# A change to a kernel

A Trainium2 kernel in raw Bass. Each change is traced through the code before it is run; then its result is given, and at the end why.

## The inputs

From the reference program:

~~~python
D_MODEL = 1024
BATCH = 1
SEQ = 512
DEPTH = 1
M_HEADS = 4
M_HEAD_DIM = 128
M_WIDTH = M_HEADS * M_HEAD_DIM
CONV_W = 4
CHUNK = 128
A_HEADS = 8
A_HEAD_DIM = 64
A_WIDTH = A_HEADS * A_HEAD_DIM
DIL_PATTERNS = ((128, 1), (512, 4), (2048, 16))
N_BUCKETS = 32
MAX_DISTANCE = 2048
MIX_WIDTH = M_WIDTH + A_WIDTH
IN_SIZES = (M_WIDTH, M_WIDTH, M_WIDTH, M_HEADS, M_HEADS, A_WIDTH, A_WIDTH, A_WIDTH)
IN_COLS = 3 * M_WIDTH + 2 * M_HEADS + 3 * A_WIDTH
PEER_HEADS = 8
N_KEYS = 128
N_EXPERTS = N_KEYS * N_KEYS
PEER_QDIM = 256
PEER_TOPK = 16
PEER_BLOCK = 128
EPS = 1e-6
DEPTH_2 = 2
CTX_LEN = 256
GRID_W = 64
N_MIXERS = 3
HEAD_DIM = 64
N_HEADS = D_MODEL // HEAD_DIM
N_KV_HEADS = max(1, N_HEADS // 4)
NA_WIN_H = 8
NA_WIN_W = 16
NA_QCOLS = 16
NA_KCOLS = NA_QCOLS + NA_WIN_W
SWA_RADIUS = 128
Q_BLOCK = 128
ROPE_THETA = 10000.0
D_FF = ((8 * D_MODEL // 3 + 127) // 128) * 128
CONV_W_2 = 3
RMS_EPS = 1e-6
NEG_INF = -1e30
N_LAYERS_NA = (DEPTH_2 + N_MIXERS - 1) // N_MIXERS
def setup_inputs(seed=0):
    out = dict(first_inputs(seed))
    for name, value in second_inputs(seed + 1).items():
        if name != "x":
            out[name + "_2"] = value
    return out
def setup_inputs(seed=0):
    import zlib
    import numpy as np
    out = dict(_drawn_inputs(seed))
    spreads = {}
    factors = {'norm1_g': 3.17,
     'conv_b': 4.444,
     'ig_b': 64.0,
     'mh_norm_g': 7.935,
     'skip_m': 8.0,
     'qn_g': 8.0,
     'kn_g': 8.0,
     'norm2_g': 8.0,
     'w_query': 4.022,
     'sub_keys1': 4.097,
     'sub_keys2': 4.085,
     'expert_u': 4.453,
     'expert_v': 4.028,
     'g_attn_2': 8.0,
     'g_ffn_2': 7.183,
     'na_g_q_2': 8.0,
     'na_g_k_2': 8.0,
     'na_rpb_2': 6.71,
     'swa_g_q_2': 8.0,
     'swa_g_k_2': 21.662,
     'swa_sink_2': 8.0,
     'ffn_conv_b_2': 7.74}
    for name, (base, spread) in spreads.items():
        noise = np.random.default_rng([zlib.crc32(name.encode()), seed]).standard_normal(out[name].shape)
        drawn = base * np.exp(spread * noise) if base else spread * noise
        out[name] = jnp.asarray(drawn.astype(out[name].dtype))
    for name, factor in factors.items():
        out[name] = (out[name] * factor).astype(out[name].dtype)
    return out
~~~

## The kernel

This version passes the check below. Parts that the changes do not touch are left out, as marked.

~~~python
import numpy as np
import concourse.bass as bass
from concourse import mybir
F32 = mybir.dt.float32
U32 = mybir.dt.uint32
FR = mybir.dt.float32r
ALU = mybir.AluOpType
ACT = mybir.ActivationFunctionType
AX_X = mybir.AxisListType.X
P = 128
BANK = 512
D = 1024
KD = D // P
SEQ = 512
CTX = 256
TOK = SEQ + CTX
TILES = SEQ // P
ALL_TILES = TOK // P
# ... lines 19 to 25 left out
HEAD = 64
N_BUCKETS = 32
PEER_HEADS = 8
TOPK = 16
N_KEYS = 128
PICKS = PEER_HEADS * TOPK
NA_HEADS = 16
KV_HEADS = 4
GRID_W = 64
ROWS = SEQ // GRID_W
RPB_H = 15
# ... lines 37 to 42 left out
PARAM_SIZES = dict(
    norm1_g=KD, conv_w=4 * M_HEADS, conv_b=M_HEADS, mh_g=M_HEADS, skip=M_HEADS, qn_g=4, kn_g=4, norm2_g=KD,
    gate_b=2 * M_HEADS, g_attn=LAYERS * KD, g_ffn=LAYERS * KD, b_mod=LAYERS * MODS,
    na_gq=1, na_gk=1, swa_gq=1, swa_gk=1, sink=NA_HEADS,
# ... lines 47 to 59 left out
PICKS_AT = 8560
H_HIGH = 10240
BIG = H_HIGH + KD * TOK
H_LOW = 47064
FREE = BIG + 3 * KD * TOK
class Chain:
    def __init__(self, sem):
        self.sem, self.n = sem, 0
# ... lines 68 to 74 left out
class Signal:
    def __init__(self, sem):
        self.sem, self.base = sem, 0
    def at(self, n):
        return n + self.base
class Core:
    def __init__(self, nc):
# ... lines 82 to 103 left out
    def sem(self, name):
        return self.nc.alloc_semaphore(name)
# ... lines 106 to 109 left out
    def par(self, name, i=0, n=1):
        return self.params[:, bass.ds(i + PARAMS[name][0], n)]
# ... lines 112 to 114 left out
PIECES = ((0, SEQ), (SEQ, CTX))
class Loads:
    def __init__(self, k, t):
        self.k, self.t = k, t
        self.x_in = [k.shared(f"chunk_in{c}") for c in range(KD)]
        self.tables_in, self.context_in = k.sem("tables_in"), k.sem("context_in")
# ... lines 121 to 126 left out
    def context(self, act):
        act.dma_start(self.k.xT[:, :, SEQ:TOK], self.t["ctxT"]).then_inc(self.context_in, 16)
class Squares:
    def __init__(self, k, pieces, at=PICKS_AT, buffers=None, direct=1):
        k.names += 1
        self.k, self.nc, self.pieces, self.width, self.direct = k, k.nc, pieces, sum(n for _, n in pieces), direct
        n = buffers or (2 if self.width <= SEQ else 1)
        self.acc = k.place(f"squares_sum{k.names}", at, self.width)
        self.sq = [k.place(f"squares{k.names}_{i}", at + (i + 1) * self.width, self.width) for i in range(n)]
        assert buffers or at != PICKS_AT or PICKS_AT + (n + 1) * self.width <= H_HIGH
        self.squared, self.added, self.sum_ready = (k.shared(s) for s in ("squares_squared", "squares_added", "norm_sum_ready"))
# ... lines 138 to 157 left out
    def count(self):
        for s, n in ((self.squared, KD), (self.added, KD - 1 - self.direct)):
            s.base += n
# ... lines 161 to 164 left out
class Ahead:
    def __init__(self, k, w, k_chunks, raw_at, split_at, parts=1, left=None, last=False):
# ... lines 167 to 176 left out
        self.loaded = [k.shared(f"ahead_in{r}") for r in range(self.n)]
# ... lines 178 to 181 left out
    def load(self, sp, split=0):
        for r in range(self.n):
            if self.left:
                sp.wait_ge(self.k.w_low.sem, split - self.left[r])
            source = self.w[r // self.parts].rearrange("p (k n) -> p k n", n=P)[:, r % self.parts * self.kp:(r % self.parts + 1) * self.kp, :]
            sp.dma_start(self.raw[r][:, :, :], source).then_inc(self.loaded[r].sem, 16)
    def round(self, act, r):
        act.wait_ge(self.loaded[r].sem, self.at[0][r] + 16)
# ... lines 190 to 196 left out
def product(k, block, w, n_chunks, k_chunks, pieces, high, low, at, epilogue, scalar=None, full=None, norm=None, parts=1,
# ... lines 198 to 217 left out
    def _(sp):
        if norm and norm.loads:
            norm.loads.x(sp)
        def load(it, r):
            sp.wait_ge(k.w_low.sem, k.w_low.at(it * RING + (r + 1)))
            source = w[it * per + r // parts].rearrange("p (k n) -> p k n", n=P)[:, r % parts * kp:(r % parts + 1) * kp, :]
            sp.dma_start(raw[r % n_raw][:, :, :], source).then_inc(k.weights_in[r % n_raw].sem, 16)
# ... lines 225 to 407 left out
class Modulation:
    def __init__(self, k, t, jobs, cond_at, at, small_at=None):
        small_at = at + MOD_RING * D if small_at is None else small_at
        self.k, self.nc, self.jobs, self.w, self.c = k, k.nc, jobs, t["w_mod"], t["cond"]
        k.names += 1
        self.cond = k.place(f"mod_cond{k.names}", cond_at, 2, D)
        self.ring = [k.place(f"mod_w{k.names}_{r}", at + r * D, D) for r in range(MOD_RING)]
        self.products = k.place(f"mod_products{k.names}", small_at, D, dtype=mybir.dt.bfloat16)
        self.sums = k.place(f"mod_sums{k.names}", small_at + D // 2, len(jobs), 2)
        self.w_in = [k.shared(f"mod_w_in{r}") for r in range(MOD_RING)]
        self.cond_in, self.cond_ready, self.used = (k.shared("mod_" + x) for x in ("cond_in", "cond_ready", "used"))
    def block(self, i, it, r):
        first, step, _ = self.jobs[i]
        return it * (RING * step) + (first + r * step)
    def load(self, sp, it, r):
        n = len(self.jobs)
        for i in range(n):
            j = r * n + i
            sp.wait_ge(self.used.sem, self.used.at(it * (RING * n) + (j + 1)))
            sp.dma_start(self.ring[j % MOD_RING][:, :], self.w[self.block(i, it, r)]).then_inc(self.w_in[j % MOD_RING].sem, 16)
    def load_cond(self, act):
        act.dma_start(self.cond[:, :, :], self.c.rearrange("p (c d) -> p c d", d=D)).then_inc(self.cond_in.sem, 16)
    def scalar(self, act):
        act.wait_ge(self.cond_in.sem, self.cond_in.at(16))
        self.nc.scalar.activation(self.cond[:, :, :], self.cond[:, :, :], ACT.Silu).then_inc(self.cond_ready.sem, 1)
    def free_ring(self, dve):
        dve.sem_inc(self.used.sem, MOD_RING)
    def vector_first(self, dve):
        dve.wait_ge(self.cond_ready.sem, self.cond_ready.at(1))
    def vector(self, dve, it, r):
        k, nc, n = self.k, self.nc, len(self.jobs)
        for i, (_, _, conds) in enumerate(self.jobs):
# ... lines 440 to 451 left out
    def count(self, passes):
        n = len(self.jobs)
        for s in self.w_in:
            s.base += 16 * n * passes
        self.used.base += RING * n * passes + MOD_RING
        self.cond_in.base += 16
        self.cond_ready.base += 1
# ... lines 459 to 464 left out
class Norm:
    def __init__(self, k, pieces, gain, shift=None, first=None, loads=None, v_context=None):
        self.k, self.nc, self.pieces, self.gain, self.shift, self.first = k, k.nc, pieces, gain, shift, first
        self.loads, self.v_context = loads, v_context
        k.names += 1
        self.width = sum(n for _, n in pieces)
        self.sq = k.place(f"norm_sq{k.names}", BIG, KD, TOK)
        self.h = k.place(f"norm_h{k.names}", BIG, KD, TOK)
        self.v, self.y, self.u = (k.place(f"norm_{x}{k.names}", BIG + (KD + i) * TOK, TOK) for i, x in enumerate("vyu"))
        self.sq_ready, self.pair_ready, self.sum_ready, self.v_ready, self.y_ready, self.h_ready = (
            k.shared(f"norm_{x}") for x in ("sq_ready", "pair_ready", "sum_ready", "v_ready", "y_ready", "h_ready"))
# ... lines 476 to 487 left out
    def scalar(self, act):
        k, nc = self.k, self.nc
        for c in range(KD):
            act.wait_ge(self.h_ready.sem, self.h_ready.at(c + 1))
            for i, (t0, n) in enumerate(self.pieces):
                h, high = self.h[:, c, t0:t0 + n], k.h_high[:, c, t0:t0 + n]
                if self.shift is None:
                    ins = nc.scalar.activation(high, h, ACT.Copy)
                else:
                    ins = nc.scalar.activation(high, h, ACT.Identity, bias=self.shift(i, c))
            ins.then_inc(k.x_high.sem, 1)
    def tensor(self, pe):
        k = self.k
        if not self.loads:
            return
        pe.wait_ge(self.loads.tables_in, 32)
        for c in range(0, KD, 2):
            pe.wait_ge(self.pair_ready.sem, self.pair_ready.at(c // 2 + 1))
            for i, (t0, n) in enumerate(self.pieces):
                mm = self.nc.tensor.matmul(k.psum[:, i, 0:n], k.const("ones"), self.sq[:, c, t0:t0 + n], start=(c == 0), stop=(c == KD - 2))
        mm.then_inc(self.sum_ready.sem, 1)
# ... lines 509 to 544 left out
    def count(self):
        if self.loads:
            for s, n in [(self.sq_ready, KD), (self.pair_ready, KD // 2)] + [(s, 16) for s in self.loads.x_in]:
                s.base += n
        for s, n in ((self.sum_ready, 1), (self.v_ready, 1), (self.y_ready, 1), (self.h_ready, KD)):
            s.base += n
def stage_rows(k, w, n_blocks, width, tiles, out, at, beside=(), n_banks=8):
# ... lines 552 to 623 left out
class First:
    def __init__(self, k):
        self.pT = k.place("projT", BIG, 16, SEQ)
        self.vm = k.place("vm", 24576, CHUNKS, BANK)
        self.va = k.place("va", 26624, CHUNKS, BANK)
        self.gates = k.place("gates", 28672, CHUNKS, 2 * M_HEADS)
        self.cT = k.place("convT", 28800, M_HEADS, SEQ)
        self.w_qk = k.place("w_qk", 30848, 2, M_HEADS, P)
        self.qT = k.place("m_qT", 31872, M_HEADS, SEQ)
        self.kT = k.place("m_kT", 33920, M_HEADS, SEQ)
        self.k_rows = k.place("m_k_rows", 35968, CHUNKS, M_HEADS, P)
        self.mixT = k.place("mixT", H_HIGH, KD, SEQ)
# ... lines 636 to 639 left out
        k.sem(s) for s in ("w_qk_in", "conv_done", "c_ready", "qk_summed", "qk_taken", "k_rows_summed"))
# ... lines 641 to 685 left out
def stage_mlstm(k, t, f, table):
# ... lines 687 to 715 left out
    with nc.Block() as block:
# ... lines 717 to 721 left out
        def _(dve):
# ... lines 723 to 745 left out
            for n in range(CHUNKS):
# ... lines 747 to 751 left out
                last = nc.vector.tensor_tensor(line[0:1, 3, s], line[0:1, 4, s], m_new, ALU.subtract)
# ... lines 753 to 817 left out
            for h in range(M_HEADS):
                dve.wait_ge(h_turned, h + 1)
                c = f.cT[:, h, :]
                V(dve, nc.vector.tensor_scalar(c, c, k.par("skip", h), None, ALU.mult))
                V(dve, nc.vector.scalar_tensor_tensor(c, ps[:, h, :], k.par("mh_g", h), c, ALU.mult, ALU.add))
# ... lines 823 to 879 left out
                        mm = nc.tensor.matmul(ps[:, 6 + h // 2, o], f.qT[:, h, n * P:(n + 1) * P], state[:, n - 1, h, :], start=True, stop=True)
                mm.then_inc(num_summed, 1)
            pe.wait_ge(h_ready, 1)
            for h in range(M_HEADS):
                for n in range(CHUNKS):
                    mm = nc.tensor.transpose(ps[:, h, n * P:(n + 1) * P], num[:, n * M_HEADS + h, 0:P], k.const("ident"))
                mm.then_inc(h_turned, 1)
# ... lines 887 to 899 stand in the diff
        self.v, self.u = (k.place(f"{name}_{x}", work_at + i * w, w) for i, x in enumerate("vu"))
        self.rows = self.nc.dram_tensor(f"{name}_factors", (P, w), F32)
        self.squared_act, self.squared_dve, self.summed, self.mean_ready, self.y_ready, self.y_done, self.y_out, self.scaled = (
            k.shared("head_norm_" + s) for s in ("squared", "y_split", "summed", "v_ready", "y_ready", "y_rounded", "spread_loaded", "scaled"))
        self.spread_in = [k.shared(f"chunk_in{i}") for i in range(n_slots)]
    def squared(self, j):
        x, pieces, _ = self.jobs[j]
        w = sum(n for _, n in pieces)
        return self.slots[j % GROUP][:, 0:w], x[:, 0:w]
    def gpsimd(self, pool):
        pass
    def sync(self, sp, s):
# ... lines 912 to 927 stand in the diff
            sp.wait_ge(self.scaled.sem, self.scaled.at(j - self.n_slots + 1))
        w = sum(n for _, n in self.jobs[j][1])
        for half in range(2):
            row = HEADS_AT_ONCE * (j % GROUP) + 2 * (j // GROUP) + half
            sp.dma_start(self.slots[j % self.n_slots][half * HEAD:(half + 1) * HEAD, 0:w], bass.AP(self.rows, row * self.width, [[0, HEAD], [1, w]])
                         ).then_inc(self.spread_in[j % self.n_slots].sem, 16)
    def scalar(self, act, s):
        nc = self.nc
        g = s // self.period
        if s == 0:
            nc.scalar.preload_act_table_set("natural_log_exp_and_others")
        if s % self.period == 0 and g < self.groups:
# ... lines 940 to 944 left out
        if s == self.groups * self.period:
# ... lines 946 to 948 left out
    def tensor(self, pe, s):
        g = (s - self.sum_after) // self.period
        if s < self.sum_after or (s - self.sum_after) % self.period or g >= self.groups:
# ... lines 952 to 954 left out
        heads = self.k.const("heads")[:, HEADS_AT_ONCE - 2 - 2 * g:2 * HEADS_AT_ONCE - 2 - 2 * g]
        for i, (t0, n) in enumerate(self.pieces):
            for t in range(GROUP):
                mm = self.nc.tensor.matmul(self.k.psum[HEADS_AT_ONCE * t:HEADS_AT_ONCE * (t + 1), 6 + i, 0:n], heads, self.slots[t][:, t0:t0 + n],
                                           start=(g == 0), stop=(g == self.groups - 1))
        mm.then_inc(self.summed.sem, 1)
    def vector(self, dve, s):
        nc = self.nc
        if s == 0:
            negate_scale(self.k, dve, self.queries)
        g = s // self.period
        if s % self.period == 0 and g < self.groups:
# ... lines 967 to 971 left out
        if s == self.mean_at:
            dve.wait_ge(self.summed.sem, self.summed.at(self.groups))
            for i, (t0, n) in enumerate(self.pieces):
                ins = nc.vector.tensor_scalar(self.v[:, t0:t0 + n], self.k.psum[:, 6 + i, 0:n], 1.0 / HEAD, EPS, ALU.mult, ALU.add)
            ins.then_inc(self.mean_ready.sem, 1)
        if s == self.factor_at:
# ... lines 978 to 980 left out
        if s >= self.scale_at:
            first = (s - self.scale_at) * self.per_step
            for j in range(first, min(first + self.per_step, self.n)):
                x, pieces, gain = self.jobs[j]
                w = sum(n for _, n in pieces)
                slot = self.spread_in[j % self.n_slots]
                dve.wait_ge(slot.sem, slot.at(32 * (j // self.n_slots + 1)))
                nc.vector.scalar_tensor_tensor(x[:, 0:w], x[:, 0:w], gain, self.slots[j % self.n_slots][:, 0:w], ALU.mult, ALU.mult).then_inc(self.scaled.sem, 1)
    def count(self):
        for s, n in ((self.squared_act, self.n // 2), (self.squared_dve, self.n // 2), (self.summed, self.groups), (self.mean_ready, 1), (self.y_ready, 1),
                     (self.y_done, 1), (self.y_out, 16), (self.scaled, self.n)):
            s.base += n
        for i, s in enumerate(self.spread_in):
            s.base += 32 * len(range(i, self.n, self.n_slots))
def stage_head_norm(k, t, name, jobs, at, small_at, table=None, queries=None):
    nc = k.nc
    H = HEADS_AT_ONCE
    n_jobs = len(jobs)
    n_sq = 2
    sq = k.place(f"{name}_sq", at, n_sq, TOK)
    spread = k.place(f"{name}_spread", at + n_sq * TOK, H // 2, P, dtype=FR, rows=H)
    v, y, u = (k.place(f"{name}_{x}", at + n_sq * TOK + H // 2 * P + i * TOK, TOK, rows=H) for i, x in enumerate(("v", "y", "u")))
    spread_in = k.place(f"{name}_spread_in", at + n_sq * TOK + H // 2 * P, H // 2, P, rows=H)
    y_high, y_low = (k.place(f"{name}_y_{x}", small_at + i * TOK, TOK, dtype=FR, rows=H) for i, x in enumerate(("high", "low")))
    counts = dict(spread_loaded=16, spread_ready=1, squared=n_jobs, summed=n_jobs, v_ready=1, y_ready=1, y_split=1, y_rounded=1, y_spread=n_jobs, scaled=n_jobs)
    sig = {x: k.shared("head_norm_" + x) for x in counts}
    wait = lambda eng, x, n: eng.wait_ge(sig[x].sem, sig[x].at(n))
    widest = max(jobs, key=lambda job: len(job[1]))[1]
    width = sum(n for _, n in widest)
    sum_of = lambda j: k.const("heads")[:, H - 2 - 2 * j:2 * H - 2 - 2 * j]
    bank = lambda j, i, n: k.psum[:, 2 + 2 * (j % 3) + i, 0:n]
    with k.nc.Block() as block:
        @block.sync
        def _(sp):
            sp.dma_start(spread_in[:, :, :], t["spread"].rearrange("h (j p) -> h j p", p=P)).then_inc(sig["spread_loaded"].sem, 16)
            if table:
                table.load(sp)
        @block.scalar
        def _(act):
            for j, (x, pieces, _) in enumerate(jobs):
# ... lines 1021 to 1024 left out
                if j == n_jobs // 2:
                    wait(act, "spread_loaded", 16)
                    nc.scalar.activation(spread[:, :, :], spread_in[:, :, :], ACT.Copy).then_inc(sig["spread_ready"].sem, 1)
# ... lines 1028 to 1032 left out
        if table:
            @block.gpsimd
            def _(pool):
                table.gpsimd(pool)
        @block.tensor
        def _(pe):
# ... lines 1039 to 1048 left out
            for j, (_, pieces, _) in enumerate(jobs):
                if j >= 3:
                    wait(pe, "scaled", j - 2)
                for i, (t0, n) in enumerate(pieces):
                    nc.tensor.matmul(bank(j, i, n), spread[:, j, :], y_high[:, t0:t0 + n], start=True, stop=False)
                    mm = nc.tensor.matmul(bank(j, i, n), spread[:, j, :], y_low[:, t0:t0 + n], start=False, stop=True)
                mm.then_inc(sig["y_spread"].sem, 1)
        @block.vector
        def _(dve):
            negate_scale(k, dve, queries)
            if table:
                table.vector_first(dve)
            wait(dve, "summed", n_jobs)
            wait(dve, "spread_ready", 1)
            for i, (t0, n) in enumerate(widest):
                ins = nc.vector.tensor_scalar(v[:, t0:t0 + n], k.psum[0:H, i, 0:n], 1.0 / HEAD, EPS, ALU.mult, ALU.add)
# ... lines 1065 to 1070 left out
            for j, (x, pieces, gain) in enumerate(jobs):
# ... lines 1072 to 1076 left out
            if table:
                table.vector_last(dve)
    counts["y_split"] = 2
    for x, n in counts.items():
        sig[x].base += n
class DilatedTable:
    LENGTH = SEQ + P
    def __init__(self, k, t, tab, at):
        self.k, self.nc, self.t, self.tab = k, k.nc, t, tab
        z = self.LENGTH
        self.rel = k.place("rel_bias", at, DIL_HEADS, rows=N_BUCKETS + 1)
        self.hot = k.place("bucket_hot", at + DIL_HEADS, z, rows=N_BUCKETS + 1)
        self.line = k.place("bias_line", at + DIL_HEADS + z, z, rows=DIL_HEADS)
        self.lines = k.place("bias_lines", at + DIL_HEADS + 2 * z, DIL_HEADS, z)
        self.tables_in, self.rel_ready, self.line_summed, self.line_ready, self.line_out, self.lines_in, self.skew_out, self.skew_in = (k.shared("table_" + s).sem for s in (
            "in", "first_ready", "summed", "last_ready", "line_out", "lines_in", "skew_out", "skew_in"))
        self.one_line = self.nc.dram_tensor("bias_line", (DIL_HEADS, z), F32)
        self.skew = self.nc.dram_tensor("skew", (DIL_HEADS, P, z), F32)
    def gpsimd(self, pool):
        pass
    def scalar(self, act, s):
        pass
    def sync(self, sp, s):
        if s == 0:
            sp.dma_start(self.rel[0:N_BUCKETS, :], self.t["rel_bias"]).then_inc(self.tables_in, 16)
            sp.dma_start(self.hot[:, :], self.t["bucket_hot"]).then_inc(self.tables_in, 16)
    def sync_last(self, sp):
        z = self.LENGTH
        sp.wait_ge(self.line_ready, 1)
        sp.dma_start(self.one_line.ap(), self.line[:, :]).then_inc(self.line_out, 16)
        sp.wait_ge(self.line_out, 16)
        sp.dma_start(self.lines[:, :, :].rearrange("p h z -> p (h z)"), bass.AP(self.one_line, 0, [[0, P], [1, DIL_HEADS * z]])).then_inc(self.lines_in, 16)
    def tensor(self, pe, s):
        if s == 0:
            pe.wait_ge(self.rel_ready, 1)
            self.nc.tensor.matmul(self.k.psum[0:DIL_HEADS, 7, 0:SEQ], self.rel[:, :], self.hot[:, 0:SEQ], start=True, stop=True)
            self.nc.tensor.matmul(self.k.psum[0:DIL_HEADS, 6, 0:P], self.rel[:, :], self.hot[:, SEQ:self.LENGTH], start=True, stop=True).then_inc(self.line_summed, 1)
            pe.wait_ge(self.line_ready, 1)
    def vector(self, dve, s):
        if s == 1:
            dve.wait_ge(self.tables_in, 32)
            nc = self.nc
            nc.vector.memset(self.rel[N_BUCKETS:N_BUCKETS + 1, :], 1.0).then_inc(self.rel_ready, 1)
            dve.wait_ge(self.line_summed, 1)
            nc.vector.tensor_scalar(self.line[:, 0:SEQ], self.k.psum[0:DIL_HEADS, 7, 0:SEQ], -1.0, None, ALU.mult)
            nc.vector.tensor_scalar(self.line[:, SEQ:self.LENGTH], self.k.psum[0:DIL_HEADS, 6, 0:P], -1.0, None, ALU.mult).then_inc(self.line_ready, 1)
    def count(self):
        for s, n in (("in", 32), ("first_ready", 1), ("summed", 1)):
            self.k.shared("table_" + s).base += n
# ... lines 1126 to 1130 left out
    def load(self, sp):
        z = self.LENGTH
        for h in range(DIL_HEADS):
            back = bass.AP(self.skew, h * P * z + P - 1, [[z - 1, P], [1, SEQ]])
            sp.dma_start(self.tab[:, h, :], back).then_inc(self.skew_in, 16)
        sp.wait_ge(self.skew_in, 16 * DIL_HEADS)
class Pair:
    def __init__(self, q, keys, bias, values, out, opens=0, stores=(), sinks=None, heads_masked=0):
        self.q, self.keys, self.bias, self.values, self.out = q, keys, bias, values, out
        self.opens, self.stores, self.sinks, self.heads_masked = opens, stores, sinks, heads_masked
        self.counts = [n for _, n in keys[0]]
        self.n_keys = sum(self.counts)
        self.n_columns = self.n_keys + (sinks is not None)
        self.tiles = self.n_keys // P
def stage_attention(k, name, pairs, scores_at, turned_at, stat_at, then, then_at, sink=None, table=None, then_after=0):
# ... lines 1146 to 1148 left out
    sc = [k.place(f"{name}_scores{i}", at, TOK) for i, at in enumerate(scores_at)]
    pT = k.place(f"{name}_probsT", turned_at, 4, TOK)
    stat = k.place(f"{name}_stat", stat_at, 2 * n_sc + NA_HEADS)
# ... lines 1152 to 1156 left out
    least = lambda w, half: stat[:, buf(w, half):buf(w, half) + 1]
    den = lambda w, half: stat[:, n_sc + buf(w, half):n_sc + buf(w, half) + 1]
    negated_sink = lambda head: stat[:, 2 * n_sc + head:2 * n_sc + head + 1]
    bank = lambda half, part, m: k.psum[:, 2 * half + part, 0:m]
    probs = lambda w, half, m: sc[buf(w, half)][:, 0:m]
    turned_tiles = k.psum[:, 4:6, :].rearrange("p b n -> p (b n)")
# ... lines 1163 to 1173 stand in the diff
                nc.gpsimd.tensor_scalar(p, p, den(w, 1), None, ALU.mult).then_inc(normed_upper.sem, 1)
                if table:
                    table.beside(pool, w)
                if w in then_at:
                    then.subtract(pool, then_at.index(w))
        @block.tensor
# ... lines 1180 to 1217 left out
        def _(dve):
# ... lines 1219 to 1227 left out
            if sink is not None:
                V(dve, nc.vector.tensor_scalar(stat[:, 2 * n_sc:2 * n_sc + NA_HEADS], sink, -1.0, None, ALU.mult))
            contexts = 0
            for w, pair in enumerate(pairs):
                if w:
                    normalise(w - 1)
                if pair.heads_masked:
                    dve.wait_ge(table.masked, pair.heads_masked)
                two = len(pair.counts) == 2
                first = [3e38 if sink is None else negated_sink(pair.sinks[half]) for half in range(2)]
                for half in range(2):
# ... lines 1239 to 1242 left out
                    if two:
# ... lines 1244 to 1246 left out
                        nc.vector.tensor_scalar(sc[buf(w, half)][:, lo:lo + m], bank(half, 1, m), 1.0, first[half], ALU.mult, ALU.min,
                                                accum_out=least(w, half)).then_inc(V.sem, 1)
                        V.n += 1
                for half in range(2):
# ... lines 1251 to 1255 left out
                    if pair.bias is None:
                        ins = nc.vector.tensor_scalar(o, bank(half, 0, m), 1.0, first[half], ALU.mult, ALU.min, accum_out=least(w, half))
                    else:
                        ins = nc.vector.tensor_tensor_reduce(o, bank(half, 0, m), pair.bias[half], 1.0, least(w, half) if two else first[half],
# ... lines 1260 to 1263 left out
        def _(act):
# ... lines 1265 to 1281 left out
            for w in range(n):
# ... lines 1283 to 1288 left out
                if w in then_at:
                    then.round(act, then_at.index(w))
            store(n - 2)
            store(n - 1)
    for s in (scored, reduced, exped, inverted, turned, copied, summed):
        s.base += 2 * n
    for s in (normed_lower, normed_upper):
        s.base += n
    scored_context.base += 2 * sum(len(pair.counts) == 2 for pair in pairs)
    stored.base += sum(len(pair.stores) for pair in pairs)
W_OUT_SPLIT = 32896
HALVES = (slice(0, HEAD), slice(HEAD, P))
def negate_scale(k, dve, column):
    k.dve(dve, k.nc.vector.tensor_scalar(column, column, -HEAD ** -0.5, None, ALU.mult))
def stage_dilated(k, t, f, tab):
    pairs = []
    for g in range(DIL_HEADS // 2):
        for i in range(TILES):
            m = (i + 1) * P
            pairs.append(Pair([f.pT[h, 8 + g, i * P:m] for h in HALVES], [[(f.pT[h, 12 + g, 0:m], m)] for h in HALVES],
                              [tab[:, 2 * g + half, (3 - i) * P:(3 - i) * P + m] for half in range(2)],
                              [lambda j, lo=g * P + half * HEAD: f.va[:, j, lo:lo + HEAD] for half in range(2)],
# ... lines 1311 to 1313 left out
    stage_attention(k, "dil", pairs, [37000 + i * TOK for i in range(6)], 37000 + 6 * TOK, PICKS_AT, ahead, (8, 12))
# ... lines 1315 to 1329 left out
def first_block(k, t, upto=99):
    f = First(k)
    with k.nc.Block() as block:
        product(k, block, t["w_projT"], 16, KD, LATENT, k.h_high, k.h_low, 28800,
                copy_to(k, lambda it, r, i: one(f.pT, it * RING + r, 0, SEQ), LATENT),
                norm=Norm(k, LATENT, lambda i, c: k.par("norm1_g", c), loads=Loads(k, t)), side=Modulation(k, t, ((0, 1, 2),), 24832, 41088))
    targets = ((f.vm, 0), (f.va, BANK), (f.gates, 2 * BANK), (None, 2 * BANK + 2 * M_HEADS))
    width = targets[-1][1] // 3
    def parts(b, i):
        for (place, at), (_, end) in zip(targets, targets[1:]):
            lo, hi = max(at, b * width), min(end, (b + 1) * width)
            if lo < hi:
                yield place[:, i, lo - at:hi - at], lo - b * width, hi - lo
# ... lines 1343 to 1349 stand in the diff
    ahead = stage_dilated(k, t, f, tab)
    query_ahead = Ahead(k, t["w_query"], KD, 43008, FREE + RING * D)
    with k.nc.Block() as block:
        high, low = k.place("mix_high", BIG, KD, SEQ, dtype=FR), k.place("mix_low", BIG + KD * SEQ, KD, SEQ, dtype=FR)
        product(k, block, t["w_out"], KD, KD, LATENT, high, low, BIG + 2 * KD * SEQ, add_to_x(k, lambda c, i: 1.0, LATENT), full=f.mixT, sums=Squares(k, LATENT),
                split_at=W_OUT_SPLIT, ahead=ahead, then=query_ahead)
    return query_ahead
class Peer:
    def __init__(self, k):
        self.qT = k.place("peer_qT", BIG, 2 * PEER_HEADS, SEQ)
        self.picks = k.place("picks", PICKS_AT, 3, SEQ)
        self.gelu = k.nc.dram_tensor("gelu_dram", (N_KEYS, N_KEYS, SEQ), F32).ap()
        self.gates = k.nc.dram_tensor("gates_dram", (SEQ // GATE_TOK, N_KEYS, N_KEYS, GATE_TOK), F32).ap()
# ... lines 1363 to 1366 left out
def stage_pick(k, t, f):
# ... lines 1368 to 1377 left out
    keys = take("keys", H2, N_KEYS)
    qs = take("qs", H2, P)
    rest = take("rest", N_KEYS)
# ... lines 1381 to 1391 left out
    at = max(at, BIG + 2 * N_KEYS * GATE_TOK)
    plane = k.place("gate_plane", BIG, 2, N_KEYS, GATE_TOK)
# ... lines 1394 to 1396 left out
    hot1, hot2 = ([take(f"{x}_{b}", group, N_KEYS) for b in range(2)] for x in ("hot1", "hot2"))
    u_raw, u_high, u_low = ([take(f"u_{x}{r}", KD, N_KEYS, dtype=d) for r in range(2)] for x, d in (("raw", F32), ("high", FR), ("low", FR)))
# ... lines 1399 to 1403 left out
    cond = k.place("pick_cond", H_LOW, KD, TOK)[:, :, SEQ:TOK]
    first_mod = MODS - LAST_CHUNKS
    scores = k.psum[:, 0:4, :].rearrange("p b (h n) -> p (b h) n", n=N_KEYS)
# ... lines 1407 to 1413 left out
    assert last_at + LAST_CHUNKS == N_KEYS
    per_chunk = 8 // group
    per_tile = GATE_CHUNKS * per_chunk
    half = GATE_CHUNKS // 2
    iota = k.const("iota")
    def chunk_in(c0, r):
        return c0 * 8 + 16 * (r // 2 + 1)
    with nc.Block() as block:
        @block.sync
        def _(sp):
            def load_u(c0, r):
                sp.wait_ge(u_split, c0 + (r + 1))
                sp.dma_start(u_raw[r % 2][:, :, :], t["expert_uT"][c0 + r].rearrange("p (k e) -> p k e", e=N_KEYS)).then_inc(u_in[r % 2], 16)
            def store_part(it, b, r):
                if r == 0:
                    sp.wait_ge(taken, it * per_tile + (4 + (b + 1) * (per_tile // 2)))
                s = slice(r * (N_KEYS // STORE_PARTS), (r + 1) * (N_KEYS // STORE_PARTS))
                place = f.gates[bass.ds(it * 2 + b, 1), :, s, :].rearrange("o e c t -> e (o c) t")
                sp.dma_start(place, plane[:, b, s, :]).then_inc(plane_out[b], 16)
            sp.dma_start(keys[:, :, :], t["keys"].rearrange("p (h n) -> p h n", n=N_KEYS)).then_inc(keys_in, 16)
# ... lines 1434 to 1461 left out
            for r in range(2):
                sp.wait_ge(gelu_out[r], 16 + 16 * (N_KEYS // 2))
# ... lines 1464 to 1475 left out
        def _(pe):
# ... lines 1477 to 1483 left out
            def spread(it, g):
                pe.wait_ge(hot_ready, it * per_tile + (g + 1))
                pe.wait_ge(taken, it * per_tile + (g + 1))
                for j in range(group):
                    mm = nc.tensor.matmul(k.psum[:, g % 4, j * P:(j + 1) * P], hot1[g % 2][:, j, :], hot2[g % 2][:, j, :], start=True, stop=True)
                mm.then_inc(summed, 1)
# ... lines 1490 to 1511 left out
        def _(act):
            def round_u(c0, r):
                act.wait_ge(u_in[r % 2], chunk_in(c0, r))
# ... lines 1515 to 1517 left out
            def chunk(c0, r, more=True):
# ... lines 1519 to 1521 left out
                act.wait_ge(gelu_out[r % 2], chunk_in(c0, r))
# ... lines 1523 to 1525 left out
            def take_gates(it, g):
# ... lines 1527 to 1531 left out
                nc.scalar.activation(o, k.psum[:, g % 4, :].rearrange("p (t c) -> p t c", c=N_KEYS), ACT.Copy).then_inc(taken, 1)
# ... lines 1533 to 1554 left out
        def _(dve):
# ... lines 1556 to 1562 left out
            with dve.Fori(0, TILES) as it:
# ... lines 1564 to 1568 left out
                for h in range(PEER_HEADS):
                    first = best[:, 2 * h, :].unsqueeze(2).to_broadcast([P, TOPK, TOPK])
# ... lines 1571 to 1581 left out
                heads = PEER_HEADS // 2
# ... lines 1583 to 1625 left out
def stage_values(k, t, f, then):
# ... lines 1627 to 1638 left out
    chunk_in = [k.shared(f"chunk_in{r}") for r in range(8)]
    v_in, p_in = [s.sem for s in chunk_in[0:4]], [s.sem for s in chunk_in[4:8]]
    chunks_before = chunk_in[0].base
# ... lines 1642 to 1644 left out
    times = N_KEYS // 8
    v_rows = t["expert_v"].rearrange("(e c) d -> c e d", c=N_KEYS)
    g_rows = f.gates.rearrange("b e c t -> e b c t")
    by_gate = lambda x: x[:, :].rearrange("p (b t) -> p b t", t=GATE_TOK)
    def loaded(it, r):
# ... lines 1650 to 1655 left out
    with nc.Block() as block:
        @block.sync
        def _(sp):
# ... lines 1659 to 1668 left out
            then.load(sp)
        @block.scalar
        def _(act):
            nc.scalar.activation(context_sq[:, :, :], k.xT[:, :, SEQ:TOK], ACT.Square).then_inc(context_squared, 1)
            with act.Fori(0, times) as it:
                for r in EIGHT:
                    act.wait_ge(v_in[r % 4], loaded(it, r))
# ... lines 1676 to 1718 left out
        def _(dve):
            dve.sem_inc(gated, 4)
            dve.sem_inc(x_added, KD)
            def prepare(it, q):
                for r in range(q * pair, (q + 1) * pair):
                    dve.wait_ge(p_in[r % 4], loaded(it, r))
# ... lines 1725 to 1738 left out
            with dve.Fori(0, times - 1) as it:
                for q in range(quads):
                    add(it, q)
                    prepare(it, q + 2)
            for q in range(quads):
                add(times - 1, q)
                if q + 2 < quads:
                    prepare(times - 1, q + 2)
    sums.count()
NA_QK_SPLIT = 42496
def peer(k, t, ahead):
    f = Peer(k)
    with k.nc.Block() as block:
        product(k, block, t["w_query"], 2 * PEER_HEADS, KD, LATENT, k.h_high, k.h_low, FREE,
                copy_to(k, lambda it, r, i: one(f.qT, it * RING + r, 0, SEQ), LATENT), norm=Norm(k, LATENT, lambda i, c: k.par("norm2_g", c)),
                side=Modulation(k, t, ((2 * KD, 1, 2),), 24832, 26880), ahead=ahead)
    stage_pick(k, t, f)
    ahead = Ahead(k, t["na_qk"], KD, H_LOW, NA_QK_SPLIT)
    stage_values(k, t, f, ahead)
    return ahead
class Layer:
    def __init__(self, k, i):
        self.qk = k.place(f"qk{i}", BIG, 2 * KD, TOK)
        self.q = self.qk[:, 0:KD, :]
        self.key = self.qk[:, KD:2 * KD, :]
        self.v = k.place(f"v_rows{i}", BIG + 2 * KD * TOK, ALL_TILES, D)
def mod_col(k, layer, which, c, piece):
    return k.modT[:, bass.ds(c + (layer * MODS + which * KD), 1), piece]
def modulated_norm(k, layer, name, first, pieces, v_context=None):
    def gains(dve):
        j = layer * MODS + (first + 1) * KD
        for i in range(len(pieces)):
# ... lines 1771 to 1807 stand in the diff
    b = Layer(k, layer)
    both = PIECES
    with k.nc.Block() as block:
        product(k, block, t["na_qk"], 2 * KD, KD, both, k.h_high, k.h_low, FREE,
# ... lines 1812 to 1822 stand in the diff
        for i in range(ALL_TILES):
            latent, c = i < TILES, i - TILES
            rows = slice(i * P, (i + 1) * P)
            at_tile = [k.psum[h, 6, rows] if latent else k.psum[h, 7, c * P:(c + 1) * P] for h in HALVES]
            stores = ()
            if i == TILES - 1:
                stores = [(b.q[:, g, 0:SEQ], k.psum[:, 6, :])]
            elif i == ALL_TILES - 1:
                stores = [(b.q[:, g, SEQ:TOK], k.psum[:, 7, 0:CTX])]
            pairs.append(Pair([b.q[h, g, rows] for h in HALVES], [([(b.key[h, g, 0:SEQ], SEQ)] if latent else []) + [x] for h, x in zip(HALVES, context)],
                              [tab[:, 2 * g + half, 7 - 2 * i:15 - 2 * i, :].rearrange("p s c -> p (s c)") for half in range(2)] if latent else None,
                              [lambda j, lo=g * P + half * HEAD, first=0 if latent else TILES: b.v[:, first + j, lo:lo + HEAD] for half in range(2)],
                              at_tile, 2 * (g - 1) + (1 if latent else 2) if g and i in (0, TILES) else 0, stores, heads_masked=2 * (g + 1) if i == 0 else 0))
    ahead = Ahead(k, t["na_o"], KD, FREE + RING * D, NA_O_SPLIT)
    behind = FREE + NA_HEADS * (RPB_H + 1) * GRID_W
    stage_attention(k, "na", pairs, [H_HIGH + i * TOK for i in range(4)] + [behind, behind + TOK], H_HIGH + 4 * TOK, PICKS_AT, ahead, (34, 40), table=table,
                    then_after=3 * ALL_TILES)
    up_ahead = Ahead(k, t[f"ffn_up{layer}"], KD, H_LOW, FFN_SPLITS[layer])
    with k.nc.Block() as block:
        high, low = split_of_q(k, "na", layer)
        product(k, block, t["na_o"], KD, KD, both, high, low, NA_O_AT, add_to_x(k, lambda c, i: mod_col(k, layer, 2, c, i), both), full=b.q, sums=Squares(k, both),
                side=Modulation(k, t, ((4 * KD, 1, 2),), NA_O_AT + RING * D, NA_O_AT + RING * D + 2 * D, FREE - 2 * D),
                split_at=NA_O_SPLIT, ahead=ahead, then=up_ahead)
    return up_ahead
def split_of_q(k, name, layer):
    return k.place(f"{name}_o_high", H_HIGH, KD, TOK, dtype=FR), k.place(f"{name}_o_low", BIG, KD, TOK, dtype=FR)
def stage_rope(k, t, jobs, at):
# ... lines 1850 to 1853 left out
    with nc.Block() as block:
# ... lines 1855 to 1858 left out
        def _(pe):
            for j, x in enumerate(jobs):
# ... lines 1861 to 1864 left out
        def _(dve):
            dve.wait_ge(rope_in.sem, rope_in.at(16))
            for j, x in enumerate(jobs):
# ... lines 1868 to 1871 left out
SWA_SPLIT, SWA_O_SPLIT = FREE - 40, FREE + 10 * TOK
SWA_AT = SWA_SPLIT + RING * D
SWA_K_SPLIT = SWA_AT + RING * D
def swa_layer(k, t, layer, ahead):
    b = Layer(k, layer)
    both = PIECES
    with k.nc.Block() as block:
        k_ahead = Ahead(k, t["swa_k"], KD, SWA_SPLIT - 2 * D - MOD_RING * D - 3 * D, SWA_K_SPLIT)
        product(k, block, t["swa_q"], KD, KD, LATENT, k.h_high, k.h_low, SWA_AT, copy_to(k, lambda it, r, i: one(b.q, it * RING + r, 0, SEQ), LATENT),
                norm=modulated_norm(k, layer, "g_attn", 0, both), split_at=SWA_SPLIT, ahead=ahead, then=k_ahead,
                side=Modulation(k, t, ((MODS + 4 * KD, 2, 1), (MODS + 4 * KD + 1, 2, 1)), SWA_SPLIT - 2 * D - MOD_RING * D, SWA_SPLIT - MOD_RING * D, PICKS_AT))
        product(k, block, t["swa_k"], KV_HEADS, KD, both, k.h_high, k.h_low, SWA_AT, copy_to(k, lambda it, r, i: one(b.key, it * RING + r, *both[i]), both),
                split_at=SWA_K_SPLIT, ahead=k_ahead)
    width = KV_HEADS * HEAD
    stage_rows(k, t["swa_v"], 1, width, ALL_TILES, lambda n, i: [(b.v[:, i, 0:width], 0, width)], FREE)
    stage_head_norm(k, t, "swa_norm", [(b.q[:, c, :], LATENT, k.par("swa_gq")) for c in range(KD)]
                    + [(b.key[:, c, :], both, k.par("swa_gk")) for c in range(KV_HEADS)], FREE, H_HIGH, queries=k.par("swa_gq"))
    stage_rope(k, t, [b.q[:, c, 0:SEQ] for c in range(KD)] + [b.key[:, c, 0:SEQ] for c in range(KV_HEADS)], FREE)
    per = 2
    pairs = []
    for g in range(KV_HEADS):
        for qc in range(per):
            for i in range(TILES):
# ... lines 1895 to 1898 left out
                value = lambda j, lo=lo, hi=hi, g=g: b.v[:, lo + j if j < hi - lo else TILES + j - (hi - lo), g * HEAD:(g + 1) * HEAD]
                pairs.append(Pair([b.q[h, q, i * P:(i + 1) * P] for h in HALVES], [[(b.key[h, g, lo * P:hi * P], m), (b.key[h, g, SEQ:TOK], CTX)] for h in HALVES],
# ... lines 1901 to 1904 left out
    stage_attention(k, "swa", pairs, [FREE + i * TOK for i in range(6)], FREE + 6 * TOK, PICKS_AT, ahead, (24, 28), sink=k.par("sink", 0, NA_HEADS))
# ... lines 1906 to 1916 left out
HOLE_AT = BIG + (FF_CHUNKS + HOLE_CHUNK) * TOK
DOWN_RAW = H_HIGH
DOWN_PLACES = (PICKS_AT, DOWN_RAW + 2 * DOWN_SIZE, HOLE_AT, DOWN_RAW + 3 * DOWN_SIZE)
DOWN_SQUARES = HOLE_AT + DOWN_SIZE + (FF_CHUNKS - HOLE_CHUNK) * TOK
class Split:
    def __init__(self, first, n, second):
        self.first, self.n, self.second = first, n, second
    def __getitem__(self, at):
        rows, c, columns = at
        return self.first[rows, c, columns] if c < self.n else self.second[rows, c - self.n, columns]
# ... lines 1927 to 2000 left out
def constants():
    f = np.float32
    p, x = np.arange(P)[:, None], np.arange(P)[None, :]
    parts = dict(
        ident=p == x, tri=p <= x, ones=np.ones((P, P)), iota=np.broadcast_to(x, (P, P)),
        heads=np.arange(HEAD)[None] == HEADS_AT_ONCE - 2 + p // HEAD, window=outside_window(), swap=p == (x // HEAD) * HEAD + (x % HEAD + HEAD // 2) % HEAD,
# ... lines 2007 to 2019 left out
    count = (dist <= 128).astype(int) + (dist % 4 == 0) + (dist % 16 == 0)
    hot[N_BUCKETS] = np.where(ok & (count > 0), np.log(np.maximum(count, 1)), NEG)
    spread = np.arange(HEADS_AT_ONCE)[:, None, None] == 2 * np.arange(HEADS_AT_ONCE // 2)[None, :, None] + p.T[None] // HEAD
# ... lines 2023 to 2029 left out
def layouts(a):
# ... lines 2031 to 2055 left out
    parts = dict(
# ... lines 2057 to 2060 left out
        na_gq=np.tile(a["na_g_q_2"][0], 2)[:, None], na_gk=np.tile(a["na_g_k_2"][0], 2)[:, None],
# ... lines 2062 to 2093 left out
~~~

## The check

Each version is built for the chip and then run in the instruction-level simulator with its race detector on. The run must end, and the outputs must be finite and agree with the reference within bounds. A version can fail by a data race, a semaphore race, a deadlock, NaN or inf, wrong values, a read of memory that it has not written, or a refusal by the build. The simulator fills memory that was never written with NaN and refuses most reads of bytes that still belong to an earlier tile.

## Change 1, to the kernel above

~~~diff
--- before.py
+++ after.py
@@ -887,13 +887,13 @@
 HEADS_AT_ONCE = 32
 GROUP = 4
 class HeadNorm:
-    def __init__(self, k, name, jobs, squares_at, row_at, work_at, n_slots, period, sum_after, mean_at, factor_at, out_at, scale_at, per_step, queries):
+    def __init__(self, k, name, jobs, squares_at, row_at, work_at, n_slots, period, sum_after, mean_at, factor_at, out_at, per_read, scale_at, per_step, queries):
         self.k, self.nc, self.jobs, self.n_slots, self.queries = k, k.nc, jobs, n_slots, queries
         self.n, self.groups = len(jobs), len(jobs) // GROUP
         self.width = max(sum(n for _, n in pieces) for _, pieces, _ in jobs)
         self.pieces = max((pieces for _, pieces, _ in jobs), key=len)
-        self.period, self.sum_after, self.mean_at, self.factor_at, self.out_at, self.scale_at, self.per_step = (
-            period, sum_after, mean_at, factor_at, out_at, scale_at, per_step)
+        self.period, self.sum_after, self.mean_at, self.factor_at, self.out_at, self.per_read, self.scale_at, self.per_step = (
+            period, sum_after, mean_at, factor_at, out_at, per_read, scale_at, per_step)
         w = self.width
         self.slots = [k.place(f"{name}_slot{i}", squares_at + i * w, w) for i in range(n_slots)]
         self.y = k.place(f"{name}_y", row_at, w)
@@ -912,16 +912,15 @@
         if s == self.out_at:
             sp.wait_ge(self.y_done.sem, self.y_done.at(1))
             sp.dma_start(self.rows.ap(), self.y[:, :]).then_inc(self.y_out.sem, 16)
+        if s == self.out_at + 1:
             sp.wait_ge(self.y_out.sem, self.y_out.at(16))
-            for j in range(min(self.n_slots, self.n)):
+        if s > self.out_at:
+            first = (s - self.out_at - 1) * self.per_read
+            for j in range(first, min(first + self.per_read, self.n)):
                 self.spread(sp, j)
-        if s > self.out_at:
-            first = self.n_slots + (s - self.out_at - 1) * self.per_step
-            for j in range(first, min(first + self.per_step, self.n)):
-                self.spread(sp, j)
-        self.last_sync = s
+        self.read = max(0, s - self.out_at) * self.per_read
     def sync_last(self, sp):
-        for j in range(self.n_slots + (self.last_sync - self.out_at) * self.per_step, self.n):
+        for j in range(self.read, self.n):
             self.spread(sp, j)
     def spread(self, sp, j):
         if j >= self.n_slots:
@@ -1163,11 +1162,15 @@
     with nc.Block() as block:
         @block.sync
         def _(sp):
+            if table:
+                table.load_others(sp)
             if then_after:
                 sp.wait_ge(reduced.sem, reduced.at(2 * then_after))
             then.load(sp)
         @block.gpsimd
         def _(pool):
+            if table:
+                table.clear(pool, table.GROUPS[1][0], NA_HEADS)
             for w, pair in enumerate(pairs):
                 pool.wait_ge(inverted.sem, inverted.at(2 * w + 2))
                 p = probs(w, 1, pair.n_keys)
@@ -1343,7 +1346,7 @@
     tab = k.place("dil_tab", H_HIGH + KD * SEQ, DIL_HEADS, SEQ)
     table = DilatedTable(k, t, tab, 40600)
     heads = HeadNorm(k, "dil_norm", [(f.pT[:, c, :], LATENT, k.par("qn_g" if c < 12 else "kn_g", c % 4)) for c in range(8, 16)], 34944, 39040, 39552, 8,
-                     period=2, sum_after=1, mean_at=6, factor_at=8, out_at=13, scale_at=14, per_step=1, queries=k.par("qn_g", 0, 4))
+                     period=2, sum_after=1, mean_at=6, factor_at=8, out_at=13, per_read=2, scale_at=15, per_step=1, queries=k.par("qn_g", 0, 4))
     stage_rows(k, t["w_projV"], 3, width, TILES, parts, 28800, (table, heads), 6)
     stage_conv(k, t, f, table)
     stage_mlstm(k, t, f, table)
@@ -1771,37 +1774,50 @@
             k.dve(dve, k.nc.vector.scalar_tensor_tensor(k.gain[:, i, :], k.modT[:, j:j + KD, i], 1.0, k.par(name, layer * KD, KD), ALU.add, ALU.mult))
     return Norm(k, pieces, lambda i, c: k.gain[:, i, c:c + 1], lambda i, c: mod_col(k, layer, first, c, i), gains, v_context=v_context)
 class NaTable:
-    BY_LOAD = 4
-    FIRST = 4
+    GROUPS = ((0, 2), (2, 4), (4, 8), (8, NA_HEADS))
     PAIRS = ALL_TILES
     def __init__(self, k, t, tab):
         self.k, self.nc, self.rows, self.tab = k, k.nc, t["rpb_rows"], tab
-        self.loaded = [k.sem(f"na_table_in{i}") for i in range(NA_HEADS // self.BY_LOAD)]
+        self.loaded = [k.sem(f"na_table_in{i}") for i in range(len(self.GROUPS))]
         self.cleared, self.masked = k.sem("na_table_cleared"), k.sem("na_heads_masked")
-    def load(self, sp):
-        sp.wait_ge(self.cleared, 2)
-        for h in range(NA_HEADS):
+    def load(self, sp, g):
+        for h in range(*self.GROUPS[g]):
             for half in range(2):
                 row = bass.AP(self.rows.tensor, h * RPB_H * GRID_W * P + GRID_W - 1, [[P - 1, GRID_W], [GRID_W * P, RPB_H], [1, GRID_W]])
-                sp.dma_start(self.tab[half * HEAD:(half + 1) * HEAD, h, half:half + RPB_H, :], row).then_inc(self.loaded[h // self.BY_LOAD], 16)
+                sp.dma_start(self.tab[half * HEAD:(half + 1) * HEAD, h, half:half + RPB_H, :], row).then_inc(self.loaded[g], 16)
+    def load_others(self, sp):
+        sp.wait_ge(self.cleared, 4)
+        for g in range(1, len(self.GROUPS)):
+            self.load(sp, g)
+    def clear(self, pool, first, end):
+        for s in (0, RPB_H):
+            self.nc.gpsimd.memset(self.tab[:, first:end, s, :], 0.0).then_inc(self.cleared, 1)
     def mask(self, pool, h):
         window = self.k.const("window").unsqueeze(1).to_broadcast([P, RPB_H + 1, GRID_W])
-        pool.wait_ge(self.loaded[h // self.BY_LOAD], 2 * 16 * self.BY_LOAD)
+        g = [h < end for _, end in self.GROUPS].index(True)
+        pool.wait_ge(self.loaded[g], 32 * (self.GROUPS[g][1] - self.GROUPS[g][0]))
         self.nc.gpsimd.tensor_tensor(self.tab[:, h, :, :], window, self.tab[:, h, :, :], ALU.subtract).then_inc(self.masked, 1)
-    def tensor(self, pe):
+    def sync(self, sp, s):
+        if s == 3:
+            sp.wait_ge(self.cleared, 2)
+            self.load(sp, 0)
+    def sync_last(self, sp):
         pass
-    def vector_first(self, dve):
+    def scalar(self, act, s):
+        pass
+    def tensor(self, pe, s):
+        pass
+    def vector(self, dve, s):
         pass
     def gpsimd(self, pool):
-        for s in (0, RPB_H):
-            self.nc.gpsimd.memset(self.tab[:, :, s, :], 0.0).then_inc(self.cleared, 1)
-        for h in range(self.FIRST):
+        self.clear(pool, *self.GROUPS[0])
+        for h in range(*self.GROUPS[0]):
             self.mask(pool, h)
     def beside(self, pool, w):
-        g, i = w // self.PAIRS, w % self.PAIRS
-        if i in (1, 3) and self.FIRST + 2 * g + i // 2 < NA_HEADS:
-            self.mask(pool, self.FIRST + 2 * g + i // 2)
-    def vector_last(self, dve):
+        h = 2 * (w // self.PAIRS) + w % self.PAIRS // 2 + 1
+        if w % self.PAIRS in (2, 4) and h < NA_HEADS:
+            self.mask(pool, h)
+    def count(self):
         pass
 NA_O_AT, NA_O_SPLIT = BIG + KD * TOK, FREE
 def na_layer(k, t, layer, ahead):
@@ -1812,11 +1828,12 @@
                 copy_to(k, lambda it, r, i: one(b.qk, it * RING + r, *both[i]), both), norm=modulated_norm(k, layer, "g_attn", 0, both, k.v_context[:, :]),
                 side=Modulation(k, t, ((MODS, 1, 2), (MODS + 2 * KD, 1, 1)), 28672, 28672 + 2 * D, 38912),
                 split_at=NA_QK_SPLIT, ahead=ahead)
-    stage_rows(k, t["na_v"], 2, BANK, ALL_TILES, lambda n, i: [(b.v[:, i, n * BANK:(n + 1) * BANK], 0, BANK)], FREE)
     tab = k.place("na_tab", FREE, NA_HEADS, RPB_H + 1, GRID_W)
     table = NaTable(k, t, tab)
-    stage_head_norm(k, t, "na_norm", [(x[:, c, :], both, k.par(g)) for x, g in ((b.q, "na_gq"), (b.key, "na_gk")) for c in range(KD)],
-                    H_HIGH, FREE + NA_HEADS * (RPB_H + 1) * GRID_W, table, queries=k.par("na_gq"))
+    rows_at = FREE + 2 * (RPB_H + 1) * GRID_W + 5 * TOK
+    heads = HeadNorm(k, "na_norm", [(x[:, c, :], both, k.par(g)) for c in range(KD) for x, g in ((b.q, "na_gq"), (b.key, "na_gk"))], rows_at - 5 * TOK, rows_at - TOK, PICKS_AT, 4,
+                     period=1, sum_after=0, mean_at=4, factor_at=5, out_at=10, per_read=3, scale_at=9, per_step=3, queries=k.par("na_gq"))
+    stage_rows(k, t["na_v"], 2, BANK, ALL_TILES, lambda n, i: [(b.v[:, i, n * BANK:(n + 1) * BANK], 0, BANK)], rows_at, (table, heads), 6)
     pairs = []
     for g in range(NA_HEADS // 2):
         context = [(b.key[h, g, SEQ:TOK], CTX) for h in HALVES]
~~~

### Trace

1. The diff, in order.
- `HeadNorm.__init__`: gains `per_read`.
- `sync`, `sync_last`: the factor row goes out at `out_at`; from `out_at + 1` on, `per_read` jobs are read back per step, through `spread_in` (`chunk_in{i}`).
- `stage_attention`: sync runs `table.load_others`; gpsimd clears heads 2 to 15.
- `first_block`: `per_read=2`, `scale_at=15`.
- `NaTable`: groups (0,2), (2,4), (4,8), (8,16); one `loaded` semaphore each; `cleared` counts 2, then 4; `beside` has a new schedule.
- `na_layer`: `stage_head_norm` is replaced by a `HeadNorm` beside `stage_rows`, at `rows_at`, on 6 banks.

2. Addresses in words. BIG = 10240 + 6144 = 16384 and FREE = 16384 + 18432 = 34816. `rows_at` = 34816 + 2048 + 3840 = 40704. Heads 0 and 1 of `tab` take 34816 to 36864. The four slots (768 each) take 36864 to 39936, and y takes 39936 to 40704. v and u take 8560 to 10096, below H_HIGH = 10240. `b.v` ends at FREE. These are disjoint.

3. Does `stage_rows` at 40704 reach `h_low` at 47064? There are 6360 words of room. Its body is left out. The dilated call puts it at 28800 with slots at 34944, which bounds that call at 6144 words for width 344; width 512 could need more if the buffers scale with width. A ring of four raw, high and low chunks at 512 would be 12 * 512 = 6144, ending at 46848. The printed lines show no overlap, but the size is not proved.

4. Dilated HeadNorm, 8 jobs, 8 slots, 24 steps. Sync step 13 stores y. Step 14 waits `y_out.at(16)` and reads jobs 0 and 1; step 17 reads 6 and 7. `j >= self.n_slots` never holds. Vector scales job 0 at step 15 and job 7 at step 22. After step 23 `read` is 20, so `sync_last` is empty. This closes.

5. NA squares and sums: 16 jobs, 4 groups, period 1. In group g the matmuls use `slots[t]`, the four square slots. Output rows are 32t + 2g + half; `spread` reads row `32*(j%4) + 2*(j//4) + half`, the same numbers. `start=(g == 0)` is issued per quadrant and per bank 6 or 7, so no `first_mm` clears another quadrant's partial sums; the Trainium skill (PSUM) gives the zero region as bank by written quadrant. Bank 7 receives 256 columns. The 32-column `heads` operand writes all 32 rows, so the mean reads nothing unwritten.

6. Mean and factor order. Vector step 4 waits `summed.at(4)`, from tensor step 3. Scalar acts at `groups * period` = 4 and vector's factor is at 5; those bodies are left out. In the dilated call the same branches stand at 4 for scalar and 6 and 8 for vector, so scalar there depends on a later vector step if it waits for the mean. The new distance from scalar's step to the mean, 0, asks for less lead. No cycle appears.

7. Does `scale_at=9` before `out_at=10` deadlock? Vector step 9 scales jobs 0 to 2, which sync reads at step 11. Sync must therefore run two steps ahead of vector. Its needs: `y_done`, after vector step 5, and the chunk loads for steps 10 and 11. A raw ring of four would let chunk 11 reuse chunk 7's slot, already finished. The ring depth is in the left-out body; nothing printed makes it too shallow.

8. Slot reuse under that schedule.
- Sync 12: jobs 3, 4, 5; jobs 4 and 5 wait `scaled` 1 and 2, both from vector 9.
- Sync 13: jobs 6, 7, 8 wait 3, 4, 5; scaled 4 and 5 come from vector 10, whose jobs 3 to 5 were read at sync 12.
- Sync 15: jobs 12, 13, 14 wait 9, 10, 11, from vector 11 and 12.
- Vector 13 takes 12 to 14. `read` = 5 * 3 = 15, so `sync_last` reads job 15 after `scaled` 12, and vector 14 takes it. Sixteen steps suffice.

The lead stays at two and no wait points back to itself.

9. Semaphore counts. Each slot receives 32 per fill and vector waits `32 * (j // 4 + 1)`. The next fill is issued only after the job that consumed the previous one, so fills cannot mix. The Trainium skill (DMA) warns about two transfers sharing a semaphore; here the wait is for the full total of both halves. `count` adds 128 to each of four. Is `chunk_in`'s base current after `stage_values`? `chunks_before = chunk_in[0].base` saves the old base, which fits an advance of the base in left-out lines; it is not shown.

10. Do the spread reads overwrite live squares? Sync reaches them after `y_done`, which follows the mean, which follows `summed.at(4)`; tensor is finished with the slots. The DRAM row is read only after `y_out` reaches 16. Scaling in place on q and k follows the squares by the same chain. Closed.

11. First table group. Pool clears slots 0 and 15 of heads 0 and 1 (`cleared` = 2), sync step 3 waits 2 and issues four DMAs, giving `loaded[0]` = 64 = 32 * 2. Pool masks both, so `masked` = 2. Half 0 fills slots 0 to 14, half 1 fills 1 to 15, and the memset supplies the remainder. Every byte is written and ordered before the mask. The memset and `tensor_tensor` are on SBUF, legal for GpSimd.

12. Other groups. Pool in attention clears heads 2 to 15 before its loop, giving 4; sync waits 4, then loads. Totals are 64, 128 and 256, equal to 32 times the heads. These bytes held slots and row buffers of the previous Block, whose work is over. Scores sit at H_HIGH and at 51200 to 52736, outside `tab`. Dilated and swa attention pass no `table`, so the new calls are skipped.

13. Mask schedule. `h = 2*(w//6) + w%6//2 + 1`: w = 2 gives 2, w = 4 gives 3, w = 8 gives 4, w = 40 gives 15; w = 44 gives 16, skipped. Vector at w = 6 requires `masked` 4. Pool reaches w = 4 once `inverted` is 10, which needs pairs 0 to 4 only. So no cycle, and the last pair of heads is ready at w = 42.

14. `then.load` after `load_others`: sync waits `reduced.at(36)`, after pairs 0 to 17, so heads 0 to 5. Those need groups 1 and 2, already issued earlier on sync; no cycle. The `Ahead` buffer's overlap with the table depends on RING, left out; the 18-pair gate on it is not altered and the masks for heads 0 to 5 finish before it.

15. PSUM. `n_banks` 6 keeps `stage_rows` on banks 0 to 5, HeadNorm on 6 and 7. The second block of six tiles reuses all six banks; its waits are in the left-out body. Gains: `negate_scale` at step 0 precedes scaling at step 9, and each job carries its own gain, so the interleaved order changes no value.

16. Weighing. All printed waits, counts and addresses agree. The riskiest access is vector's read of a spread slot at step 9, closed by `slot.at(32 * (j // n_slots + 1))` and sync's two-step lead. Residual doubt lies in the ring depth and size of `stage_rows` and in `chunk_in`'s base. The forecast is a pass.

Verdict before the run: it passes the check (chance of passing: 75 in 100).

### Result

The version failed with a data race.

~~~text
RaceCondition: Single-core race (core 0)
WRITE(na_norm_slot0_8890) without proper synchronization with prior op READ(na_norm_slot0_8890) which is DVE instruction #3090, but this WRITE is only synchronized with DVE instructions through #3087. The current op is SDMA packets on HWDGE queue of SP (qSPDynamicHW) engines 0,1,2,3,4,5,6,7,8,9,10,11,12,13,14,15 (#702 on engine 0).
Prior Instruction I-9135 : DVE TensorScalarPtr wait:S[chunk_in0]>=80 out=[dt.float32@qk0_7923_set:[[12288, 128], [1, 768]]] in=[dt.float32@qk0_7923_set:[[12288, 128], [1, 768]], dt.float32@params_50_set+188:[[560, 128], [1, 1]], dt.float32@na_norm_slot0_8890_set:[[768, 128], [1, 768]]] op0=AluOpType.mult reverse0=False op1=AluOpType.mult reverse1=False apply_transpose=False is_tensor_scalar_addr=False is_scalar_tensor_tensor=True is_tensor_tensor_scan=False negate_second_output=False  update:S[head_norm_scaled]++1
Current Instruction I-8940 :  SP DMACopy wait:S[head_norm_spread_loaded]>=32 out=[dt.float32@na_norm_slot0_8890_set:[[768, 64], [1, 768]]] in=[dt.float32@na_norm_factors_set:[[0, 64], [1, 768]]] queue=qSPDynamicHW mode=Copy oob_is_err=True cce_op=AluOpType.bypass single_packet=False ant_dge_precooked=False  update:S[chunk_in0]+=16
~~~

## Trying a fix

The current op waits for `head_norm_spread_loaded` >= 32, so it is job 0's first spread into `na_norm_slot0`. The prior op is DVE's scaling, which waits only for `chunk_in0` >= 80. That number is 48 + 32 for j = 0: `Loads` counts 16, the dilated `HeadNorm` 32, and `stage_values`, which fills its chunks on the same semaphores, evidently adds nothing to `base`. Its fills, likely 512 per semaphore, have already passed 80, so DVE scaled from slot 0 before the spread was issued. Step 9 inferred the opposite about the base. The new `HeadNorm` in `na_layer` is the first later user of the stale base. A repair can record the peer fills in all eight `chunk_in` signals. `stage_values` owns them, and its `loaded` already gives each last total.

~~~diff
--- before.py
+++ after.py
@@ -1748,4 +1748,6 @@
                 if q + 2 < quads:
                     prepare(times - 1, q + 2)
+    for i, s in enumerate(chunk_in):
+        s.base = loaded(times - 1, 4 + i % 4)
     sums.count()
 NA_QK_SPLIT = 42496
~~~

The last prepared chunks wait for `loaded(times - 1, r)` with r from 4 to 7, on both `v_in` and `p_in`, so these values should equal the final counts. Slot waits then start above every peer fill, and DVE must wait for both halves of its own spread. A wrong total would deadlock or race. The other risk is hidden until now: with `scale_at=9`, sync must really run two steps ahead through left-out ring waits. A pass is more likely than not. Chance of passing: 77 in 100.

The patched version passed the check.

The pass confirms the stale `base`, and that the patched totals of `chunk_in0` to `chunk_in3` served `na_norm`; the version was not run on a chip. It is a cure: scaling now waits for its own fills, and no part of the change is given up. That `loaded` "already gives each last total" was a guess at left-out lines. No later printed stage waits on `chunk_in4` to `chunk_in7`, so their totals stay unproven.

## Why change 1 failed

Rule, from the code: when a stage waits on a shared Signal through `at(n)` for its own increments, its `base` must equal all increments that earlier stages made, because `at(n)` adds only that number to the wait. Before the change `stage_head_norm` spread its factors through PSUM, and no printed stage after `stage_values` waited on `chunk_in`, so the missing total did no harm.

A chip would be harmed: the wait passes on old counts, so scaling can use leftover squares or half-landed data. The Trainium skill (DMA) says only the full increment means landed data.

The trace in hindsight. Step 9 asked the right question, whether `chunk_in`'s base is current after `stage_values`, then let `chunks_before = chunk_in[0].base` stand as a sign that the base advances. A saved old base proves no advance. The stage's printed end is only `sums.count()`, where `HeadNorm.count` and `Norm.count` add their own `spread_in` and `x_in` totals. That asymmetry, with `v_in` taken from `chunk_in[0:4]`, should have raised the weight of the suspicion.

The claim in step 9 that fills cannot mix is false in the failing version: increments left from `stage_values` meet the waits. That "the wait is for the full total of both halves" is false for the same reason. Steps 7 and 8 assumed that vector at step 9 is held until sync's reads land; it was not, so the order they derived did not hold. Step 16 picked the right access and closed it with the very wait that was stale, though it kept the base as a doubt. Its sentence that all printed waits and counts agree is false for `chunk_in`, whose base lags the fills of `stage_values`. In the patched version that wait holds vector back.

To carry over. When a change makes a stage reuse a shared semaphore for its own increments after another stage, total every earlier stage's increments and check that each is added to the stored base; a stage that was the last user may never have needed to.
